# A change to a kernel

A Trainium2 kernel in Tile for eight cores. Each change is traced through the code before it is run; then its result is given, and at the end why.

## The reference

~~~python
import jax, jax.numpy as jnp
from jax import lax
import numpy as np
D_MODEL = 1024
BATCH = 1
SEQ = 512
DEPTH = 2
CHUNK = 64
N_MIXERS = 2
FOX_HEADS = 16
FOX_HEAD_DIM = D_MODEL // FOX_HEADS
FOX_Q_BLOCK = 128
FOX_IN = 3 * D_MODEL + FOX_HEADS
GLA_HEADS = 4
GLA_KEY_DIM = D_MODEL // 2
GLA_VAL_DIM = D_MODEL
GLA_DK = GLA_KEY_DIM // GLA_HEADS
GLA_DV = GLA_VAL_DIM // GLA_HEADS
GLA_GATE_RANK = 16
GLA_GATE_TAU = 16.0
GLA_IN = 2 * GLA_KEY_DIM + GLA_VAL_DIM + GLA_GATE_RANK + GLA_VAL_DIM
D_FF = 4 * D_MODEL
EPS = 1e-6
N_FOX_LAYERS = (DEPTH + 1) // 2
N_GLA_LAYERS = DEPTH // 2
kernel_name = 'fox_gla_hybrid_trunk'
def rms_norm(x, g):
    xf = x.astype(jnp.float32)
    y = xf * lax.rsqrt(jnp.mean(xf * xf, axis=-1, keepdims=True) + EPS)
    return (y * g.astype(jnp.float32)).astype(x.dtype)
def fox_mixer(h, w_in, b_f, w_out):
    B, S, _ = h.shape
    H, HD, QB = FOX_HEADS, FOX_HEAD_DIM, FOX_Q_BLOCK
    proj = h @ w_in
    q, k, v, f_logit = jnp.split(proj, [D_MODEL, 2 * D_MODEL, 3 * D_MODEL], axis=-1)
    q = q.reshape(B, S, H, HD)
    k = k.reshape(B, S, H, HD)
    v = v.reshape(B, S, H, HD)
    log_f = jax.nn.log_sigmoid((f_logit + b_f).astype(jnp.float32))
    c = jnp.cumsum(log_f, axis=1).transpose(0, 2, 1)
    nqb = S // QB
    q_blocks = q.reshape(B, nqb, QB, H, HD).transpose(1, 0, 3, 2, 4)
    cq_blocks = c.reshape(B, H, nqb, QB).transpose(2, 0, 1, 3)
    t_blocks = jnp.arange(S).reshape(nqb, QB)
    k_pos = jnp.arange(S)
    scale = HD ** -0.5
    def block(args):
        qb, cqb, tb = args
        logits = jnp.einsum('bhqd,bshd->bhqs', qb, k).astype(jnp.float32) * scale
        logits = logits + cqb[..., :, None] - c[:, :, None, :]
        mask = k_pos[None, :] <= tb[:, None]
        logits = jnp.where(mask, logits, -jnp.inf)
        p = jax.nn.softmax(logits, axis=-1)
        return jnp.einsum('bhqs,bshd->bqhd', p.astype(v.dtype), v)
    o = lax.map(block, (q_blocks, cq_blocks, t_blocks))
    o = o.transpose(1, 0, 2, 3, 4).reshape(B, S, D_MODEL)
    return o @ w_out
def gla_mixer(h, w_in, w_gate_up, b_gate, g_norm, w_out):
    B, S, _ = h.shape
    H, DK, DV, C = GLA_HEADS, GLA_DK, GLA_DV, CHUNK
    n = S // C
    proj = h @ w_in
    splits = [GLA_KEY_DIM, 2 * GLA_KEY_DIM, 2 * GLA_KEY_DIM + GLA_VAL_DIM,
              2 * GLA_KEY_DIM + GLA_VAL_DIM + GLA_GATE_RANK]
    q, k, v, z_lr, r = jnp.split(proj, splits, axis=-1)
    g = jax.nn.log_sigmoid((z_lr @ w_gate_up + b_gate).astype(jnp.float32)) / GLA_GATE_TAU
    def to_chunks(t, d):
        return t.astype(jnp.float32).reshape(B, n, C, H, d).transpose(1, 0, 3, 2, 4)
    qc = to_chunks(q, DK) * (DK ** -0.5)
    kc = to_chunks(k, DK)
    vc = to_chunks(v, DV)
    bc = jnp.cumsum(to_chunks(g, DK), axis=3)
    causal = jnp.tril(jnp.ones((C, C), dtype=bool))
    def step(state, inp):
        qj, kj, vj, bj = inp
        diff = bj[:, :, :, None, :] - bj[:, :, None, :, :]
        decay = jnp.exp(jnp.where(causal[:, :, None], diff, -jnp.inf))
        attn = jnp.einsum('bhtk,bhsk,bhtsk->bhts', qj, kj, decay)
        o = jnp.einsum('bhts,bhsv->bhtv', attn, vj) + \
            jnp.einsum('bhtk,bhkv->bhtv', qj * jnp.exp(bj), state)
        b_last = bj[:, :, -1, :]
        k_dec = kj * jnp.exp(b_last[:, :, None, :] - bj)
        state = state * jnp.exp(b_last)[..., None] + jnp.einsum('bhsk,bhsv->bhkv', k_dec, vj)
        return state, o
    state0 = jnp.zeros((B, H, DK, DV), jnp.float32)
    _, o = lax.scan(step, state0, (qc, kc, vc, bc))
    o = o.transpose(1, 0, 3, 2, 4).reshape(B, S, H, DV)
    o = o * lax.rsqrt(jnp.mean(o * o, axis=-1, keepdims=True) + EPS) * g_norm.astype(jnp.float32)
    o = o * jax.nn.silu(r.astype(jnp.float32)).reshape(B, S, H, DV)
    return o.reshape(B, S, D_MODEL).astype(h.dtype) @ w_out
def sqrelu_mlp(h, w_up, w_down):
    return jnp.square(jax.nn.relu(h @ w_up)) @ w_down
def setup_float32(seed: int = 0) -> dict:
    key = jax.random.key(0)
    ks = jax.random.split(key, 14)
    D = D_MODEL
    nrm = jax.random.normal
    x = nrm(ks[0], (BATCH, SEQ, D), jnp.float32)
    fox_w_in = nrm(ks[1], (N_FOX_LAYERS, D, FOX_IN), jnp.float32) * D ** -0.5
    fox_b_f = jax.random.uniform(ks[2], (N_FOX_LAYERS, FOX_HEADS), jnp.float32, 0.0, 3.0)
    fox_w_out = nrm(ks[3], (N_FOX_LAYERS, D, D), jnp.float32) * D ** -0.5
    gla_w_in = nrm(ks[4], (N_GLA_LAYERS, D, GLA_IN), jnp.float32) * D ** -0.5
    gla_w_gate_up = nrm(ks[5], (N_GLA_LAYERS, GLA_GATE_RANK, GLA_KEY_DIM), jnp.float32) * GLA_GATE_RANK ** -0.5
    gla_b_gate = 0.1 * nrm(ks[6], (N_GLA_LAYERS, GLA_KEY_DIM), jnp.float32)
    gla_norm_g = 1.0 + 0.05 * nrm(ks[7], (N_GLA_LAYERS, GLA_DV), jnp.float32)
    gla_w_out = nrm(ks[8], (N_GLA_LAYERS, GLA_VAL_DIM, D), jnp.float32) * GLA_VAL_DIM ** -0.5
    mlp_w_up = nrm(ks[9], (DEPTH, D, D_FF), jnp.float32) * D ** -0.5
    mlp_w_down = nrm(ks[10], (DEPTH, D_FF, D), jnp.float32) * D_FF ** -0.5
    norm_mix_g = 1.0 + 0.05 * nrm(ks[11], (DEPTH, D), jnp.float32)
    norm_mlp_g = 1.0 + 0.05 * nrm(ks[12], (DEPTH, D), jnp.float32)
    norm_final_g = 1.0 + 0.05 * nrm(ks[13], (D,), jnp.float32)
    return {'x': x, 'fox_w_in': fox_w_in, 'fox_b_f': fox_b_f, 'fox_w_out': fox_w_out,
            'gla_w_in': gla_w_in, 'gla_w_gate_up': gla_w_gate_up, 'gla_b_gate': gla_b_gate,
            'gla_norm_g': gla_norm_g, 'gla_w_out': gla_w_out,
            'mlp_w_up': mlp_w_up, 'mlp_w_down': mlp_w_down,
            'norm_mix_g': norm_mix_g, 'norm_mlp_g': norm_mlp_g, 'norm_final_g': norm_final_g}
def reference_float32(x, fox_w_in, fox_b_f, fox_w_out, gla_w_in, gla_w_gate_up, gla_b_gate,
              gla_norm_g, gla_w_out, mlp_w_up, mlp_w_down, norm_mix_g, norm_mlp_g,
              norm_final_g):
    h = x
    for i in range(DEPTH):
        j = i // N_MIXERS
        hn = rms_norm(h, norm_mix_g[i])
        if i % N_MIXERS == 0:
            h = h + fox_mixer(hn, fox_w_in[j], fox_b_f[j], fox_w_out[j])
        else:
            h = h + gla_mixer(hn, gla_w_in[j], gla_w_gate_up[j], gla_b_gate[j],
                              gla_norm_g[j], gla_w_out[j])
        h = h + sqrelu_mlp(rms_norm(h, norm_mlp_g[i]), mlp_w_up[i], mlp_w_down[i])
    return rms_norm(h, norm_final_g)
_drawn_inputs = setup_float32
def setup_float32(seed=0):
    import zlib
    import numpy as np
    out = dict(_drawn_inputs(seed))
    spreads = {}
    factors = {'gla_b_gate': 2.983, 'gla_norm_g': 3.142}
    for name, (base, spread) in spreads.items():
        noise = np.random.default_rng([zlib.crc32(name.encode()), seed]).standard_normal(out[name].shape)
        drawn = base * np.exp(spread * noise) if base else spread * noise
        out[name] = __import__('jax').numpy.asarray(drawn.astype(out[name].dtype))
    for name, factor in factors.items():
        out[name] = (out[name] * factor).astype(out[name].dtype)
    return out
def setup_inputs():
    return {k: jnp.asarray(v).astype(jnp.bfloat16) for k, v in setup_float32(0).items()}
def reference(**inputs):
    out = reference_float32(**{k: v.astype(jnp.float32) for k, v in inputs.items()})
    return jax.tree.map(lambda v: v.astype(jnp.bfloat16), out)
~~~

## The kernel

This version passes the check below. Parts that the changes do not touch are left out, as marked.

~~~python
import numpy as np
from concourse import mybir
import concourse.bass as bass
AF = mybir.ActivationFunctionType
OP = mybir.AluOpType
AX = mybir.AxisListType
BF = mybir.dt.bfloat16
F32 = mybir.dt.float32
U16 = mybir.dt.uint16
D = 1024
KT = 8
NCH = 4
T = 128
TC = 16
EPS = 1e-6
NEG = -1.0e30
ALL = ("core_a", "core_b", "hbm")
INF = 1e9
def input_shard_spec():
    return {
        "fox_b_f": (None, ALL),
        "fox_w_out": (None, ALL, None),
        "gla_w_gate_up": (None, None, ("core_a", "core_b")),
        "gla_b_gate": (None, ("core_a", "core_b")),
        "gla_norm_g": (None, "hbm"),
        "gla_w_out": (None, ALL, None),
# ... lines 27 to 29 left out
def _const_table():
    p = np.arange(128)[:, None]
    f = np.arange(128)[None, :]
    ident = (p == f).astype(np.float32)
    mqk = np.where(f <= p, 0.0, NEG).astype(np.float32)
    mkq = np.where(p <= f, 0.0, NEG).astype(np.float32)
    gmask = ((f >= p) & (f // 64 == p // 64)).astype(np.float32)
    pair = ((p % 16 == f % 16) & (p // 32 == f // 32)).astype(np.float32)
    stack = (p % 16 == np.arange(16)[None, :]).astype(np.float32)
# ... lines 39 to 43 left out
    tab = np.ascontiguousarray(np.concatenate([ident, stack, nm, mqk, mkq, pair, gmask], axis=1))
    return (tab.view(np.uint32) >> 16).astype(np.uint16)
class _Op:
    def __init__(self, alts, out, ins, after=None):
        self.alts, self.out, self.ins, self.after = alts, out, ins, after
# ... lines 49 to 53 left out
def _cost(eng, meth, out, ins):
    n = max([_n(out)] + ([_n(ins[0])] if meth == "tensor_reduce" else []))
# ... lines 56 to 62 left out
class _Eng:
    def __init__(self, name, eng):
        self.name, self.eng = name, eng
    def __getattr__(self, meth):
        def call(*a, **k):
            aps = [v for v in list(a) + list(k.values()) if hasattr(v, "tensor")]
            fn = getattr(self.eng, meth)
            out = aps[0]
            ins = aps[1:]
            return _Op([(self.name, lambda: fn(*a, **k), _cost(self.name, meth, out, ins))], out, ins)
# ... lines 73 to 76 left out
class _Wait:
    def __init__(self, flag):
        self.flag = flag
# ... lines 80 to 82 left out
class _Sched:
    def __init__(self, psum):
        self.clk = {e: 0.5 for e in ("pe", "act", "dve", "pool", "sp")}
        self.ready, self.used, self.owner = {}, {}, {}
        self.flags, self.live = set(), []
# ... lines 88 to 101 left out
    def est1(self, alt, op):
        eng = alt[0]
        t = self.clk[eng]
        for a in op.ins:
# ... lines 106 to 112 left out
    def est(self, item):
        if isinstance(item, _Wait):
            return -1.0 if item.flag in self.flags else INF
# ... lines 116 to 119 left out
            for a in item.need:
                t = max(t, self.dep("pe", a))
            return t
        if isinstance(item, list):
            return max(self.est1(o.alts[0], o) for o in item)
        return min(self.est1(a, item) for a in item.alts)
    def emit(self, op):
        alt = min(op.alts, key=lambda a: self.est1(a, op) + a[2])
        eng, fn, cost = alt
        if eng == "pe" and self.clk["pe"] < 6.0:
            cost *= 1.6
# ... lines 131 to 137 stand in the diff
        if op.after is not None:
            self.dma = max(self.dma, e + 0.25) + 0.73
            e = self.dma + op.after
            self.owner[k] = "dma"
        else:
            self.owner[k] = eng
        self.ready[k] = max(e, self.ready.get(k, 0.0))
    def free(self, *tiles):
        for t in tiles:
            k = t[:].tensor.name
            b = self.held.pop(k)
            self.banks[b] = max(self.used.get(k, {"x": 0.0}).values()) + 0.15
    def do(self, item):
        if isinstance(item, _Wait):
# ... lines 152 to 182 left out
def kernel(tc, ins, outs):
    nc = tc.nc
    ET = mybir.EngineType
    with tc.manual_schedule(engines={ET.PE, ET.Activation, ET.DVE, ET.Pool, ET.SP}):
        _body(tc, nc, ins, outs)
def _body(tc, nc, ins, outs):
    out = outs[0]
    x = ins["x"]
    pe, dve, act, sp, pool = nc.tensor, nc.vector, nc.scalar, nc.sync, nc.gpsimd
    P_, V_, A_, G_ = _Eng("pe", pe), _Eng("dve", dve), _Eng("act", act), _Eng("pool", pool)
    SYNC = mybir.DependencyInfo(mybir.DependencyClass.Sync, mybir.DependencyReason.DATA)
# ... lines 194 to 197 left out
    def mul(o, i, s):
        n = _n(o)
        more = [s] if hasattr(s, "tensor") else []
        return _Op([("act", lambda: act.mul(o, i, s), 0.075 + n * 0.00083),
                    ("dve", lambda: dve.tensor_scalar(o, i, s, None, OP.mult), 0.07 + n * 0.00104)], o, [i] + more)
# ... lines 203 to 209 left out
    E_ = _Either()
    tab = _const_table()
    NTAB = tab.shape[1]
    tab_d = nc.inline_tensor(tab, name="ctab")
    NA = 146
    sb = tc.sbuf_pool(name="sb", bufs=1)
    ps = tc.psum_pool(name="ps", bufs=1)
    with sb as sb, ps as ps:
        sd = _Sched(ps)
        def bank(shape, dt, name, *need):
            return _Bank(shape, dt, name, list(need))
        xs = sb.tile([T, D], BF, name="xs")
        sp.dma_start(out=xs[:], in_=x[0, 0:T, :])
        pid = sp.partition_id()
        act.preload_act_table_set("natural_log_exp_and_others")
        ctab = sb.tile([128, NTAB], U16, name="ctab_sb")
        act.dma_start(out=ctab[:, 0:NA], in_=tab_d[:, 0:NA])
        gl = sb.tile([16, 128], BF, name="gl")
        act.dma_start(out=gl[:], in_=ins["norm_mix_g"].rearrange("l (k p) -> (l k) p", p=128))
        wi = ins["fox_w_in"]
        wfq = [sb.tile([128, KT, 128], BF, name=f"wfq{j}") for j in range(3)]
        wfr = sb.tile([128, KT, 2], BF, name="wfr")
        xo = sb.tile([TC, NCH, D], BF, name="xo")
        def load_fox(j):
            sp.dma_start(out=wfq[j][:], in_=wi[0, :, bass.ds(pid * 128 + j * D, 128)].rearrange("(k p) c -> p k c", p=128))
        load_fox(2)
        sp.dma_start(out=xo[:], in_=x[0].rearrange("(c r t) d -> r t c d", c=NCH, t=TC)[bass.ds(pid, 1), :, :, :].squeeze(0))
        load_fox(0)
        load_fox(1)
        sp.dma_start(out=wfr[:], in_=wi[0, :, bass.ds(pid * 2 + 3 * D, 2)].rearrange("(k p) c -> p k c", p=128))
        bf2 = sb.tile([1, 2], BF, name="bf2")
        sp.dma_start(out=bf2[:], in_=ins["fox_b_f"][:, :])
        sp.dma_start(out=ctab[:, NA:], in_=tab_d[:, NA:])
        glb = sb.tile([25, 128], BF, name="glb")
        sp.dma_start(out=glb[0:16, :], in_=ins["norm_mlp_g"].rearrange("l (k p) -> (l k) p", p=128))
# ... lines 245 to 252 stand in the diff
                paced.append(d)
            if t:
                sd.ready[dst.tensor.name] = t
        wfo = sb.tile([128, D], BF, name="wfo")
        load(wfo[:], ins["fox_w_out"][0, :, :], 12.0)
# ... lines 258 to 270 stand in the diff
        wz = sb.tile([128, KT, 16], BF, name="wz")
# ... lines 272 to 288 stand in the diff
        mkq = cb16(NA + 128, 128)
        pairm = cb16(NA + 256, 128)
        gmask = sb.tile([128, 128], U16, name="gmask")
        rst = sb.tile([128, 128], F32, name="rst")
        onesb = sb.tile([128, 128], BF, name="onesb")
        onesf = sb.tile([128, 128], F32, name="onesf")
        epst = sb.tile([128, 1], F32, name="epst")
        wfp = sb.tile([128, KT, 128], BF, name="wfp")
        bfr = sb.tile([1, 128], BF, name="bfr")
        qa = [[sb.tile([128, T], BF, name=f"qa{h}{c}") for c in range(NCH)] for h in range(2)]
        ka = [[sb.tile([128, T], BF, name=f"ka{h}{c}") for c in range(NCH)] for h in range(2)]
        vx = [sb.tile([128, 3, 64], BF, name=f"vx{c}") for c in range(NCH)]
        mz = [sb.tile([128, 128], BF, name=f"mz{c}") for c in range(NCH)]
        at = [sb.tile([128, 128], BF, name=f"at{c}") for c in range(NCH)]
        kz = [sb.tile([128, 2, 128], BF, name=f"kz{c}") for c in range(NCH)]
        fc = [sb.tile([128, T], F32, name=f"fc{c}") for c in range(NCH)]
        gT = sb.tile([128, 16], F32, name="gT")
        gT2 = sb.tile([128, 25], F32, name="gT2")
        fb = sb.tile([128, 2], F32, name="fb")
        gb = sb.tile([128, 1], F32, name="gb")
        wc = sb.tile([128, KT, 128], BF, name="wc")
        wzT = sb.tile([16, KT, 128], BF, name="wzT")
        S = sb.tile([128, 128], F32, name="S")
# ... lines 312 to 318 stand in the diff
        hn0 = sb.tile([128, KT, T], BF, name="hn0")
        hres = [sb.tile([128, KT, TC], F32, name=f"h{c}") for c in range(NCH)]
        PW = 1026
        parts, recvs, mys, alls = {}, {}, {}, {}
        for b in range(4):
            for c in range(NCH):
                recvs[b, c] = recvs[0, c] if b == 3 else sb.tile([128, PW if b == 2 else D], BF, name=f"recv{b}{c}")
        for b in range(5):
            for c in range(0 if b else 1, NCH):
                mys[b, c] = sb.tile([128, KT, TC], BF, name=f"my{b}{c}")
                alls[b, c] = sb.tile([128, KT, 128] if b == 4 else [128, 8, KT, TC], BF, name=f"all{b}{c}")
        so = [t[:] for (b, c), t in recvs.items() if b < 3] + [t[:] for t in alls.values()]
        GCOL = {1: (gT2, 0), 2: (gT, 8), 3: (gT2, 8), 4: (gT2, 16)}
        for c in range(NCH):
            for h, (b, mb) in enumerate(((64, 96), (96, 64))):
# ... lines 334 to 338 left out
            pool.memset(F(mz[c][:]), 0.0)
# ... lines 340 to 346 left out
        with tc.collective(replica_groups=[list(range(8))], shared_outs=so, sems=36) as cc:
            sems = list(cc.sems)
            def xchg(dst, src, **kw):
                def fire():
                    s = sems.pop(0)
                    inc = cc.remote_dma_broadcast_einops(dst, src, remote_sem=s, **kw)
                    cc.wait_inc(s, inc, acquire=[dst])
                return _Op([("pool", fire, 0.1)], dst, [src], after=0.35)
            def setup():
                pw = yield bank([128, T], F32, "pw")
                while sd.clk["pe"] < 9.0:
                    yield P_.matmul(pw[:], onesb[:], onesb[:], start=True, stop=True)
                sd.free(pw)
            def gains():
                pgl = yield bank([128, 16], BF, "pgl", gl[:])
                yield P_.transpose(pgl[:], gl[:], ident[0:16, 0:16])
# ... lines 363 to 369 stand in the diff
                pbf = yield bank([128, 1], F32, "pbf", bfr[:])
                yield P_.matmul(pbf[:], bfr[:], onesb[0:1, 0:1], start=True, stop=True)
                yield V_.tensor_copy(fb[:, 0:1], pbf[:])
                yield V_.tensor_scalar(fb[:, 1:2], pbf[:], -1.0, None, OP.mult)
                sd.free(pbf)
                sd.flags.add("fconst")
            def gains2():
                pgl = yield bank([128, 25], BF, "pgl2", glb[:])
                yield P_.transpose(pgl[:], glb[:], ident[0:25, 0:25])
                yield V_.tensor_copy(gT2[:], pgl[:])
                sd.free(pgl)
                yield V_.tensor_copy(gmask[:], cb16(NA + 384, 128))
            def own():
                N = NCH * TC
                px = yield bank([128, KT, N], BF, "pown", xo[:])
                for k in range(KT):
                    yield [P_.transpose(px[:, k, c * TC:(c + 1) * TC], xo[:, c, k * 128:(k + 1) * 128],
                                        ident[0:TC, 0:TC]) for c in range(NCH)]
                sq0 = sb.tile([128, KT, N], BF, name="sq0")
                yield A_.activation(sq0[:], px[:], AF.Square)
                hg0 = sb.tile([128, KT, N], F32, name="hg0")
                yield V_.tensor_tensor(hg0[:], px[:], gT[:, 0:8].unsqueeze(2).to_broadcast([128, KT, N]), OP.mult)
                ps0 = yield bank([128, N], F32, "ps0", sq0[:])
                yield [P_.matmul(ps0[:], onesb[:], sq0[:, k, :], start=(k == 0), stop=(k == KT - 1)) for k in range(KT)]
                rs0 = sb.tile([128, N], F32, name="rs0")
                yield A_.activation(rs0[:], ps0[:], AF.Ln, bias=epst[:], scale=1.0 / D)
                sd.free(ps0)
# ... lines 397 to 413 stand in the diff
                    pw = yield bank([128, 4, 128], F32, "pwc", wzT[:])
                    yield [P_.matmul(pw[:, k, :], wzT[:, q * 4 + k, :], gu[:], start=True, stop=True) for k in range(4)]
                    yield copy(wc[:, q * 4:(q + 1) * 4, :], pw[:])
                    sd.free(pw)
                pb = yield bank([128, 1], F32, "pgb", gub[:])
                yield P_.matmul(pb[:], gub[:], onesb[0:1, 0:1], start=True, stop=True)
                yield V_.tensor_copy(gb[:], pb[:])
                sd.free(pb)
                sd.flags.add("gconst")
            def pre():
                a = sb.tile([128, 1], F32, name="ssa")
                b = sb.tile([128, 1], F32, name="ssb")
                sq = tmp(0, "sqa", [128, 512], BF, "ls")
                sv = tmp(0, "sqb", [128, 512], BF, "gmn")
                yield A_.activation(sq[:], xs[:, 0:512], AF.Square, accum_out=a[:])
                yield V_.scalar_tensor_tensor(sv[:], xs[:, 512:1024], 1.0, xs[:, 512:1024], OP.mult, OP.mult, accum_out=b[:])
                yield V_.tensor_tensor(a[:], a[:], b[:], OP.add)
                yield A_.activation(a[:], a[:], AF.Ln, bias=epst[:], scale=1.0 / D)
                yield A_.activation(a[:], a[:], AF.Exp, scale=-0.5)
                px = yield bank([128, KT, T], BF, "px", a[:])
# ... lines 434 to 440 stand in the diff
                                       gT[:, 4:8].unsqueeze(2).to_broadcast([128, 4, T]), OP.mult)
                sd.free(px)
                sd.flags.add(("hn", 0))
            def boundary(b, c, stage):
                p0 = sd.cur.prio
                sd.cur.prio = (-1, c)
# ... lines 447 to 453 stand in the diff
                    l1 = tmp(c, "l1", [128, 1], F32)
                    yield A_.activation(l1[:], pq[:], AF.Ln, bias=epst[:], scale=1.0 / 256)
# ... lines 456 to 462 stand in the diff
                pr = yield bank([128, KT, TC], F32, f"pr{b}{c}", rv[:], sk)
                yield [P_.matmul(pr[:, k, :], rv[:, k * 128:(k + 1) * 128], sk, start=True, stop=True) for k in range(KT)]
                h = hres[c]
                yield V_.tensor_tensor(h[:], pr[:], h[:], OP.add)
                sd.free(pr)
                gt, g0 = GCOL[b + 1]
                gain = gt[:, g0:g0 + 8].unsqueeze(2).to_broadcast([128, KT, TC])
                my = mys[b + 1, c]
                if b in (0, 2):
                    yield V_.tensor_tensor(my[:], h[:], gain, OP.mult)
                    sd.spawn(rownorm(c), (stage, c))
                else:
                    sq = tmp(c, "sq", [128, KT, TC], BF)
                    yield V_.tensor_tensor(sq[:], h[:], h[:], OP.mult)
                    hg = tmp(c, "hg", [128, KT, TC], F32)
                    yield E_.tensor_tensor(hg[:], h[:], gain, OP.mult)
                    pss = yield bank([128, TC], F32, f"pss{b}{c}", sq[:])
                    yield [P_.matmul(pss[:], onesb[:], sq[:, k, :], start=(k == 0), stop=(k == KT - 1)) for k in range(KT)]
                    rs = tmp(c, "rs", [128, TC], F32)
                    yield A_.activation(rs[:], pss[:], AF.Ln, bias=epst[:], scale=1.0 / D)
                    sd.free(pss)
                    yield A_.activation(rs[:], rs[:], AF.Exp, scale=-0.5)
# ... lines 485 to 491 stand in the diff
                    yield xchg(alls[4, c][:], ft[:].rearrange_multi_partition("(k t) d -> k t d", k=8), repeat="R k t d -> S (R t) k d")
                else:
                    yield xchg(alls[b + 1, c][:], my[:], repeat="R p k t -> S p R k t")
                sd.cur.prio = (stage, c)
            def rownorm(c):
                sq = tmp(c, "sq", [128, KT, TC], BF)
                yield E_.tensor_tensor(sq[:], hres[c][:], hres[c][:], OP.mult)
                pss = yield bank([128, TC], F32, f"prn{c}", sq[:])
                yield [P_.matmul(pss[:], onesb[:], sq[:, k, :], start=(k == 0), stop=(k == KT - 1)) for k in range(KT)]
                rs = tmp(c, "rs", [128, TC], F32)
# ... lines 502 to 508 stand in the diff
                return parts[b, c]
            def out_proj(b, c, lhs, w):
                pt = new_part(b, c)
                n = len(lhs)
                for hf in range(2):
                    po = yield bank([128, 512], F32, f"po{b}{c}{hf}", lhs[-1])
                    for f in range(n):
                        yield P_.matmul(po[:], lhs[f], w(f, hf), start=(f == 0), stop=(f == n - 1))
                    sd.spawn(evac(b, c, hf, po), sd.cur.prio)
                yield _Wait(("ev", b, c, 0))
                yield _Wait(("ev", b, c, 1))
            def evac(b, c, hf, po):
                yield copy(parts[b, c][:, hf * 512:(hf + 1) * 512], po[:])
                sd.free(po)
                sd.flags.add(("ev", b, c, hf))
            R = slice(64, 99)
            def fchain(c, pf):
                a = tmp(c, "fa", [128, T], F32, "rr")
                mn = tmp(c, "fmn", [128, T], F32, "bb")
                yield A_.activation(a[R, :], pf[R, :], AF.Abs, bias=fb[R, 0:1])
                yield A_.activation(mn[R, :], pf[R, :], AF.Relu, bias=fb[R, 1:2], scale=-1.0)
                sd.free(pf)
                yield A_.activation(a[R, :], a[R, :], AF.Exp, scale=-1.0)
                yield A_.activation(a[R, :], a[R, :], AF.Ln, bias=1.0)
                yield E_.tensor_tensor(a[R, :], a[R, :], mn[R, :], OP.add)
                if c:
                    yield _Wait(("c", c - 1))
                cn = fc[c]
                yield V_.tensor_tensor_scan(cn[R, :], onesf[R, :], a[R, :],
                                            0.0 if c == 0 else fc[c - 1][R, T - 1:T], OP.mult, OP.add)
                sd.flags.add(("c", c))
                hi = tmp(c, "fhi", [128, T], BF, "km")
                yield E_.tensor_copy(hi[R, :], cn[R, :])
                t1 = tmp(c, "ft1", [128, T], F32, "bc")
                yield V_.scalar_tensor_tensor(t1[R, :], hi[R, :], nm1[R, :], cn[R, :], OP.mult, OP.add)
                mid = tmp(c, "fmid", [128, T], BF, "qm")
                yield E_.tensor_copy(mid[R, :], t1[R, :])
                for h, b in ((0, 64), (1, 96)):
                    r = slice(b, b + 3)
                    yield V_.scalar_tensor_tensor(ka[h][c][r, :], mid[r, :], nm2[r, :], t1[r, :], OP.mult, OP.add)
                sd.flags.add(("f", c))
            def pass1(c, h, mb):
                s1 = yield bank([128, 4, T], F32, f"s1{c}{h}", qa[h][c][:], ka[h][c][:])
# ... lines 552 to 558 stand in the diff
            def pass2(c, h, pT):
                s2 = yield bank([128, 4, T], F32, f"s2{c}{h}", qa[h][c][:])
# ... lines 561 to 567 stand in the diff
            def fox(c):
                hn = alls[0, c] if c else hn0
                rhs = (lambda k: hn[:, :, k, :]) if c else (lambda k: hn[:, k, :])
                pr = sd.cur.prio
                yield _Wait(("hn", c))
                for j in (2, 0, 1):
                    pj = yield bank([128, T], F32, f"pj{c}{j}", hn[:], wfq[j][:])
                    yield [P_.matmul(pj[:], wfq[j][:, k, :], rhs(k), start=(k == 0), stop=(k == KT - 1))
                           for k in range(KT)]
                    sd.spawn(qkv(c, j, pj), pr)
                    if j == 2:
                        yield _Wait("fconst")
                        pf = yield bank([128, T], F32, f"pff{c}", hn[:], wfp[:])
                        yield [P_.matmul(pf[:], wfp[:, k, :], rhs(k), start=(k == 0), stop=(k == KT - 1))
                               for k in range(KT)]
                        sd.spawn(fchain(c, pf), (-1, c))
                for j in range(3):
                    yield _Wait(("qkv", c, j))
                yield _Wait(("f", c))
                if c:
                    yield _Wait(("kv", c - 1))
                sd.flags.add(("kv", c))
                for h, mb in ((0, 96), (1, 64)):
                    sd.spawn(pass1(c, h, mb), pr)
# ... lines 592 to 598 stand in the diff
                pts = [tmp(c, f"pT{h}", [128, 4, T], BF, "ls" if h == 0 else "gmn") for h in range(2)]
                for h in range(2):
                    sd.spawn(pass2(c, h, pts[h]), pr)
                yield _Wait(("p2", c, 0))
                yield _Wait(("p2", c, 1))
                po = yield bank([128, 2, T], F32, f"pav{c}", pts[0][:], pts[1][:])
                yield [P_.matmul(po[:, h, :], vx[kt][:, h:h + 2, :], pts[h][:, kt, :], start=(kt == 0), stop=(kt == c))
                       for h in range(2) for kt in range(c + 1)]
                den = tmp(c, "den", [128, T], F32, "eq")
                yield A_.activation(den[0:64, :], po[64:128, 0, :], AF.Ln)
                yield A_.activation(den[64:128, :], po[0:64, 1, :], AF.Ln)
                yield A_.activation(den[:], den[:], AF.Exp, scale=-1.0)
                oT = tmp(c, "oT", [128, T], BF, "y")
                yield V_.tensor_tensor(oT[0:64, :], po[0:64, 0, :], den[0:64, :], OP.mult)
                yield V_.tensor_tensor(oT[64:128, :], po[64:128, 1, :], den[64:128, :], OP.mult)
                sd.free(po)
                yield from out_proj(0, c, [oT[:]], lambda f, hf: wfo[:, hf * 512:(hf + 1) * 512])
            def qkv(c, j, pj):
                if j == 2:
                    vT = tmp(c, "vT", [128, T], BF)
# ... lines 619 to 625 stand in the diff
                    for h in range(2):
                        src = pj[h * 64:(h + 1) * 64, :]
                        yield (mul(qa[h][c][0:64, :], src, 0.125) if j == 0 else copy(ka[h][c][0:64, :], src))
                    sd.free(pj)
                sd.flags.add(("qkv", c, j))
            def relu2(c, q, pu, u2):
                r = tmp(c, f"relu{q}", [128, 2, T], BF, ("rr", "bb")[q])
                yield A_.activation(r[:], pu[:], AF.Relu)
                sd.free(pu)
                yield V_.tensor_tensor(u2[:], r[:], r[:], OP.mult)
                sd.flags.add(("u", sd.cur.tag))
            def mlp(l, c):
                hn = alls[1 + 2 * l, c]
                us, ws = [], []
                for q in range(2):
                    pu = yield bank([128, 2, T], F32, f"pu{l}{c}{q}", hn[:], wup[l][1][:])
                    for f in range(2):
                        ff = 2 * q + f
                        yield [P_.matmul(pu[:, f, :], wup[l][k // 4][:, k % 4, ff * 128:(ff + 1) * 128], hn[:, :, k, :],
                                         start=(k == 0), stop=(k == KT - 1)) for k in range(KT)]
# ... lines 646 to 648 left out
                for q in range(2):
                    yield _Wait(("u", l, c, q))
                yield from out_proj(1 + 2 * l, c, us, lambda f, hf: wdn[l][f // 2][:, f % 2, hf * 512:(hf + 1) * 512])
            def relu2(l, c, q, pu, u2):
# ... lines 653 to 655 left out
                yield V_.tensor_tensor(u2[:], r[:], r[:], OP.mult)
                sd.flags.add(("u", l, c, q))
            GT = {}
            def gate(c, pg):
# ... lines 660 to 662 left out
                yield V_.tensor_scalar(mn[:, 0, :], pg[:, 0, :], gb[:], 0.0, OP.add, OP.min)
                yield A_.activation(ls[:, 0, :], ls[:, 0, :], AF.Exp, scale=-1.0)
                yield A_.activation(ls[:, 0, :], ls[:, 0, :], AF.Ln, bias=1.0)
                yield E_.tensor_tensor(ls[:, 0, :], mn[:, 0, :], ls[:, 0, :], OP.subtract)
                bb = tmp(c, "bb", [128, 2, 64], F32)
                yield V_.tensor_tensor_scan(bb[:].rearrange("p a b -> p (a b)"), rst[:], ls[:, 0, :], 0.0, OP.mult, OP.add)
                bc = tmp(c, "bc", [128, 2, 64], F32)
                yield E_.tensor_tensor(bc[:], bb[:], bb[:, :, 31:32].to_broadcast([128, 2, 64]), OP.subtract)
                yield E_.tensor_scalar(bc[:], bc[:], 1280.0, -1280.0, OP.min, OP.max)
# ... lines 672 to 680 left out
                sd.flags.add(("gate", c))
            def silu(c, pg):
# ... lines 683 to 686 left out
                yield V_.tensor_scalar(mn[:], pg[:], 0.0, None, OP.min)
                yield V_.tensor_copy(rr[:], pg[:])
                sd.free(pg)
                yield A_.activation(ls[:], ls[:], AF.Exp, scale=-1.0)
                yield A_.activation(ls[:], ls[:], AF.Ln, bias=1.0)
                yield E_.tensor_tensor(ls[:], mn[:], ls[:], OP.subtract)
                sr = tmp(c, "mr2", [128, T], F32, "sr")
                yield A_.activation(sr[:], ls[:], AF.Exp)
                yield E_.tensor_tensor(sr[:], rr[:], sr[:], OP.mult)
                GT["sr", c] = sr
                sd.flags.add(("silu", c))
            def gv(c, pv0):
                vT = tmp(c, "vT", [128, T], BF)
# ... lines 700 to 706 stand in the diff
                GT["v", c] = v
                sd.flags.add(("gv", c))
            def gla(c):
                hn = alls[2, c]
                pr = sd.cur.prio
                def proj(name, w, bt=None):
                    pj = yield bank([128, 2, T] if bt else [128, T], F32, f"{name}{c}", hn[:], w[:])
                    yield [P_.matmul(pj[:, 0, :] if bt else pj[:], w[:, k, :], hn[:, :, k, :],
                                     start=(k == 0), stop=(k == KT - 1)) for k in range(KT)]
                    return pj
                yield _Wait("gconst")
                pg = yield from proj("pgg", wc, True)
                sd.spawn(gate_free(c, pg), (-1, c))
                pk0 = yield from proj("pgk", wg[1])
                pq0 = yield from proj("pgq", wg[0])
                pv0 = yield from proj("pgv0", wg[3])
                sd.spawn(gv(c, pv0), pr)
                prr = yield from proj("pgr", wg[2])
                sd.spawn(silu(c, prr), pr)
                yield _Wait(("gate", c))
                eq, ek, ee = GT[c]
                km = tmp(c, "km", [128, T], BF)
                yield V_.tensor_tensor(km[:], pk0[:], ek[:], OP.mult)
                sd.free(pk0)
                qm = tmp(c, "qm", [128, T], BF)
                yield V_.scalar_tensor_tensor(qm[:], pq0[:], float(128 ** -0.5), eq[:], OP.mult, OP.mult)
                sd.free(pq0)
# ... lines 734 to 740 stand in the diff
                kv = yield bank([128, 2, 128], F32, f"kv{c}", kz[c][:])
                for j in range(2):
                    yield P_.matmul(kv[:, j, :], kz[c][:, j, :], v[:], start=True, stop=True)
                sd.spawn(intra(c, km, qm), pr)
                if c:
                    yield _Wait(("S", c - 1))
                sms = []
                for j in range(2):
                    if c == 0 and j == 0:
                        yield A_.mul(S[:], kv[:, j, :], ee[:, 2, j:j + 1])
                        continue
                    sm = tmp(c, f"sm{j}", [128, 128], BF)
                    yield E_.tensor_scalar(sm[:], S[:], ee[:, 0, j:j + 1], None, OP.mult)
# ... lines 754 to 758 left out
                    yield V_.scalar_tensor_tensor(S[:], S[:], ee[:, 1, j:j + 1], kvs[:], OP.mult, OP.add)
                sd.free(kv)
                sd.flags.add(("S", c))
                yield _Wait(("intra", c))
                yield _Wait(("silu", c))
                sr = GT["sr", c]
                po = yield bank([128, T], F32, f"pgo{c}", at[c][:], sms[-1][1][:])
                yield P_.matmul(po[:], v[:], at[c][:], start=True, stop=False, skip_group_check=True)
                for j, sm in sms:
                    yield P_.matmul(po[:, j * 64:(j + 1) * 64], sm[:], qm[:, j * 64:(j + 1) * 64], start=False,
                                    stop=(j == 1), skip_group_check=True)
                y = tmp(c, "y", [128, T], BF)
                yield V_.scalar_tensor_tensor(y[:], po[:], gT2[:, 24:25], sr[:], OP.mult, OP.mult)
                sd.spawn(sumsq(c, po), (-1, c))
                yield from out_proj(2, c, [y[:]], lambda f, hf: wgo[:, hf * 512:(hf + 1) * 512])
                yield _Wait(("ss", c))
# ... lines 775 to 782 left out
            def intra(c, km, qm):
                pa = yield bank([128, 128], F32, f"pa{c}", km[:], qm[:])
                yield P_.matmul(pa[:], km[:], qm[:], start=True, stop=True)
                yield V_.copy_predicated(at[c][:], gmask[:], pa[:])
                sd.free(pa)
                sd.flags.add(("intra", c))
            def sumsq(c, po):
                o2 = tmp(c, "o2", [128, T], BF)
                yield A_.activation(o2[:], po[:], AF.Square)
                sd.free(po)
                pt = new_part(2, c)
                pss = yield bank([128, 1], F32, f"pgss{c}", o2[:])
                yield P_.matmul(pss[:], o2[:], onesb[:, 0:1], start=True, stop=True)
                yield V_.tensor_copy(pt[:, D:D + 1], pss[:])
                yield V_.scalar_tensor_tensor(pt[:, D + 1:D + 2], pss[:], 1.0, pt[:, D:D + 1], OP.mult, OP.subtract)
                sd.free(pss)
# ... lines 799 to 804 stand in the diff
                yield from gla(c)
                yield from boundary(2, c, 3)
                yield from mlp(1, c)
                yield from boundary(3, c, 4)
                a = alls[4, c]
# ... lines 810 to 817 stand in the diff
            sd.spawn(pre(), (-3, 1))
            sd.spawn(own(), (-2, 0))
            for c in range(NCH):
                sd.spawn(chunk(c), (0, c))
            sd.spawn(gains2(), (6, 0))
            sd.spawn(gateconst(), (6, 1))
            sd.spawn(setup(), (9, 0))
            sd.run()
~~~

## The check

Each version is built for the chip and then run in the instruction-level simulator with its race detector on. The run must end, and the outputs must be finite and agree with the reference within bounds. A version can fail by a data race, a semaphore race, a deadlock, NaN or inf, wrong values, a read of memory that it has not written, or a refusal by the build. The simulator fills memory that was never written with NaN and refuses most reads of bytes that still belong to an earlier tile. Tile gives a tile its slot at its first write; tiles of one tag take their slots in the order in which the code first writes them, while other ready work may be reordered; a deadlock over slots is found when the kernel is built. The race detector takes semaphore waits and drains, with what follows from them, as order. Queue order serves between TensorE's matmuls and transposes, except in the row-tile case below; on another engine it does not order a compute instruction's write after an earlier compute instruction's read, whatever the distance. It also counts as data races, when nothing orders them, two engines on one PSUM bank and 32-partition quadrant, reads included; two matmuls from different row tiles of one tiling mode into one bank and quadrant; and two Pool instructions in which different Q7 cores both read or both write the same 16 partitions, the cores being counted from each operand's start partition. A wait on an engine's compute instruction covers its earlier compute instructions. Most reads of SBUF or PSUM bytes last written under another tensor's name are refused, padding included.

## Change 1, to the kernel above

~~~diff
--- before.py
+++ after.py
@@ -131,7 +131,7 @@
         s = self.est1(alt, op)
         e = s + cost
         self.clk[eng] = e
-        fn()
+        op.res = fn()
         for a in op.ins + [op.out]:
             self.used.setdefault(self.key(a), {})[eng] = e
         k = self.key(op.out)
@@ -245,8 +245,10 @@
         sp.dma_start(out=glb[16:24, :], in_=ins["norm_final_g"].rearrange("(k p) -> k p", p=128))
         sp.dma_start(out=glb[24:25, :], in_=ins["gla_norm_g"][:, :])
         paced = []
-        def load(dst, src, t=None, big=True):
+        def load(dst, src, t=None, big=True, hold=None):
             d = sp.dma_start(out=dst, in_=src)
+            if hold is not None:
+                tc.add_manual_dep(d.ins, hold.ins.name, SYNC, reason="first exchanges go ahead of the weights")
             if big:
                 if len(paced) >= 2:
                     tc.add_manual_dep(d.ins, paced[-2].ins.name, SYNC, reason="pace the weight loads")
@@ -258,13 +260,13 @@
         wup = [[sb.tile([128, 4, 512], BF, name=f"wup{l}{q}") for q in range(2)] for l in range(2)]
         wdn = [[sb.tile([128, 2, D], BF, name=f"wdn{l}{q}") for q in range(2)] for l in range(2)]
         def load_mlp(l, t):
+            hold, t = (t, 13.0) if l == 0 else (None, t)
             u = ins["mlp_w_up"][l, :, :].rearrange("(k p) c -> p k c", p=128)
             d = ins["mlp_w_down"][l, :, :].rearrange("(k p) c -> p k c", p=128)
             for q in range(2):
-                load(wup[l][q][:], u[:, q * 4:(q + 1) * 4, :], t + 1.6 * q)
+                load(wup[l][q][:], u[:, q * 4:(q + 1) * 4, :], t + 1.6 * q, hold=hold)
             for q in range(2):
                 load(wdn[l][q][:], d[:, q * 2:(q + 1) * 2, :], t + 3.2 + 1.6 * q)
-        load_mlp(0, 17.0)
         gi = ins["gla_w_in"]
         headi = pid // 2
         wg = [sb.tile([128, KT, 128], BF, name=f"wg{j}") for j in range(4)]
@@ -272,17 +274,19 @@
         gu = sb.tile([16, 128], BF, name="gu")
         gub = sb.tile([1, 128], BF, name="gub")
         wgo = sb.tile([128, D], BF, name="wgo")
-        load(wz[:], gi[0, :, 2048:2064].rearrange("(k p) c -> p k c", p=128), 24.0, False)
-        load(gu[:], ins["gla_w_gate_up"][0, :, :], 24.5, False)
-        load(gub[:], ins["gla_b_gate"][:, :], 25.0, False)
-        for i, (j, off) in enumerate([(2, pid * 128 + 2064), (3, pid * 128 + 1024), (0, headi * 128), (1, headi * 128 + 512)]):
-            load(wg[j][:], gi[0, :, bass.ds(off, 128)].rearrange("(k p) c -> p k c", p=128), 27.0 + 1.5 * i)
-        load(wgo[:], ins["gla_w_out"][0, :, :], 33.0)
-        load_mlp(1, 35.0)
+        def loads(hold):
+            load_mlp(0, hold)
+            load(wz[:], gi[0, :, 2048:2064].rearrange("(k p) c -> p k c", p=128), 20.0, False)
+            load(gu[:], ins["gla_w_gate_up"][0, :, :], 20.0, False)
+            load(gub[:], ins["gla_b_gate"][:, :], 20.5, False)
+            for i, (j, off) in enumerate([(1, headi * 128 + 512), (0, headi * 128), (3, pid * 128 + 1024), (2, pid * 128 + 2064)]):
+                load(wg[j][:], gi[0, :, bass.ds(off, 128)].rearrange("(k p) c -> p k c", p=128), 22.0 + 1.6 * i)
+            load(wgo[:], ins["gla_w_out"][0, :, :], 28.0)
+            load_mlp(1, 30.0)
         F = lambda a: a.bitcast(F32)
         cb16 = lambda o, n: ctab[:, o:o + n].bitcast(BF)
-        ident = sb.tile([128, 128], BF, name="ident")
-        stack = sb.tile([128, 16], BF, name="stack")
+        ident = cb16(0, 128)
+        stack = cb16(128, 16)
         nm = sb.tile([128, 2], F32, name="nm")
         nm1, nm2 = nm[:, 0:1], nm[:, 1:2]
         mqk = cb16(NA, 128)
@@ -312,7 +316,6 @@
         sk2 = [sb.tile([128, TC], BF, name=f"sk2{c}") for c in range(NCH)]
         pool.memset(onesb[:], 1.0)
         pool.memset(epst[:], EPS)
-        dve.tensor_copy(ident[:], cb16(0, 128))
         pool.memset(bfr[:], 0.0)
         pool.memset(F(wfp[:]), 0.0)
         pool.memset(onesf[:], 1.0)
@@ -363,7 +366,6 @@
                 yield V_.tensor_copy(gT[:, 0:16], pgl[:])
                 sd.free(pgl)
                 yield V_.tensor_copy(nm[:], cb16(144, 2))
-                yield V_.tensor_copy(stack[:], cb16(128, 16))
                 for h, b in ((0, 64), (1, 96)):
                     yield V_.tensor_copy(wfp[:, :, b:b + 3], wfr[:, :, h:h + 1].to_broadcast([128, KT, 3]))
                     yield V_.tensor_copy(bfr[:, b:b + 3], bf2[:, h:h + 1].to_broadcast([1, 3]))
@@ -397,17 +399,21 @@
                 yield A_.activation(rs0[:], rs0[:], AF.Exp, scale=-0.5)
                 for c in range(1, NCH):
                     cs = slice(c * TC, (c + 1) * TC)
-                    yield V_.tensor_tensor(mys[0, c][:], hg0[:, :, cs], rs0[:, cs].unsqueeze(1).to_broadcast([128, KT, TC]),
-                                           OP.mult)
+                    op = V_.tensor_tensor(mys[0, c][:], hg0[:, :, cs], rs0[:, cs].unsqueeze(1).to_broadcast([128, KT, TC]),
+                                          OP.mult)
+                    yield op
                     yield xchg(alls[0, c][:], mys[0, c][:], repeat="R p k t -> S p R k t")
                     sd.flags.add(("hn", c))
+                loads(op.res)
+                sd.flags.add("loaded")
                 sd.cur.prio = (6, 0)
                 for c in range(NCH):
                     yield copy(hres[c][:], px[:, :, c * TC:(c + 1) * TC])
                 sd.free(px)
             def gateconst():
+                yield _Wait("loaded")
                 pt = yield bank([16, KT, 128], BF, "pwz", wz[:])
-                yield [P_.transpose(pt[:, k, :], wz[:, k, :], ident[:]) for k in range(KT)]
+                yield [P_.transpose(pt[:, k, :], wz[:, k, :], ident) for k in range(KT)]
                 yield copy(wzT[:], pt[:])
                 sd.free(pt)
                 for q in range(2):
@@ -434,7 +440,7 @@
                 for q in range(2):
                     qs = slice(q * 512, (q + 1) * 512)
                     yield V_.tensor_scalar(xs[:, qs], xs[:, qs], a[:], None, OP.mult)
-                    yield [P_.transpose(px[:, k, :], xs[:, k * 128:(k + 1) * 128], ident[:]) for k in range(q * 4, q * 4 + 4)]
+                    yield [P_.transpose(px[:, k, :], xs[:, k * 128:(k + 1) * 128], ident) for k in range(q * 4, q * 4 + 4)]
                 for k in range(4):
                     yield A_.mul(hn0[:, k, :], px[:, k, :], gT[:, k:k + 1])
                 yield V_.tensor_tensor(hn0[:, 4:8, :], px[:, 4:8, :],
@@ -447,7 +453,7 @@
                 w = PW if b == 2 else D
                 rv = recvs[b, c]
                 yield xchg(rv[:], parts[b, c][:, 0:w], rearrange="R (S t) e -> S (R t) e")
-                sk = stack[:]
+                sk = stack
                 if b == 2:
                     pq = yield bank([128, 1], F32, f"pq{c}", rv[:])
                     yield [P_.matmul(pq[:], pairm, rv[:, D + j:D + j + 1], start=(j == 0), stop=(j == 1)) for j in range(2)]
@@ -456,7 +462,7 @@
                     sd.free(pq)
                     yield A_.activation(l1[:], l1[:], AF.Exp, scale=-0.5)
                     sk = tmp(c, "sk", [128, TC], BF)
-                    yield V_.tensor_scalar(sk[:], stack[:], l1[:], None, OP.mult)
+                    yield V_.tensor_scalar(sk[:], stack, l1[:], None, OP.mult)
                     sk = sk[:]
                 elif b != 0:
                     sk = sk2[c][:]
@@ -485,7 +491,7 @@
                     yield V_.tensor_tensor(my[:], hg[:], rs[:].unsqueeze(1).to_broadcast([128, KT, TC]), OP.mult)
                 if b == 3:
                     pf = yield bank([128, 128], BF, f"pf{c}", my[:])
-                    yield P_.transpose(pf[:], my[:].rearrange("p k t -> p (k t)"), ident[:])
+                    yield P_.transpose(pf[:], my[:].rearrange("p k t -> p (k t)"), ident)
                     ft = tmp(c, "ft", [128, 128], BF)
                     yield copy(ft[:], pf[:])
                     sd.free(pf)
@@ -502,7 +508,7 @@
                 yield A_.activation(rs[:], pss[:], AF.Ln, bias=epst[:], scale=1.0 / D)
                 sd.free(pss)
                 yield A_.activation(rs[:], rs[:], AF.Exp, scale=-1.0)
-                yield E_.tensor_tensor(sk2[c][:], rs[:], stack[:], OP.mult)
+                yield E_.tensor_tensor(sk2[c][:], rs[:], stack, OP.mult)
             def new_part(b, c):
                 if (b, c) not in parts:
                     parts[b, c] = sb.tile([128, PW], BF, name=f"part{b}{c}", tag=f"part{c}")
@@ -552,7 +558,7 @@
                 for kt in range(c):
                     yield P_.matmul(s1[:, kt, :], qa[h][c][:], ka[h][kt][:], start=True, stop=True, skip_group_check=True)
                 yield [P_.matmul(s1[:, c, :], qa[h][c][:], ka[h][c][:], start=True, stop=False, skip_group_check=True),
-                       P_.matmul(s1[:, c, :], ident[:], mqk, start=False, stop=True, skip_group_check=True)]
+                       P_.matmul(s1[:, c, :], ident, mqk, start=False, stop=True, skip_group_check=True)]
                 yield V_.tensor_reduce(mz[c][:, mb:mb + 1], s1[:, 0:c + 1, :], AX.XY, OP.max, negate=True)
                 sd.free(s1)
                 sd.flags.add(("p1", c, h))
@@ -561,7 +567,7 @@
                 for kt in range(c):
                     yield P_.matmul(s2[:, kt, :], ka[h][kt][:], qa[h][c][:], start=True, stop=True, skip_group_check=True)
                 yield [P_.matmul(s2[:, c, :], ka[h][c][:], qa[h][c][:], start=True, stop=False, skip_group_check=True),
-                       P_.matmul(s2[:, c, :], ident[:], mkq, start=False, stop=True, skip_group_check=True)]
+                       P_.matmul(s2[:, c, :], ident, mkq, start=False, stop=True, skip_group_check=True)]
                 yield A_.activation(pT[:, 0:c + 1, :], s2[:, 0:c + 1, :], AF.Exp)
                 sd.free(s2)
                 sd.flags.add(("p2", c, h))
@@ -592,7 +598,7 @@
                 yield _Wait(("p1", c, 0))
                 yield _Wait(("p1", c, 1))
                 pm = yield bank([128, T], F32, f"pm{c}", mz[c][:])
-                yield P_.matmul(pm[:], mz[c][:], ident[:], start=True, stop=True)
+                yield P_.matmul(pm[:], mz[c][:], ident, start=True, stop=True)
                 yield copy(qa[0][c][96:97, :], pm[96:97, :])
                 yield copy(qa[1][c][64:65, :], pm[64:65, :])
                 sd.free(pm)
@@ -619,7 +625,7 @@
                     yield copy(vT[:], pj[:])
                     sd.free(pj)
                     pv = yield bank([128, T], BF, f"pv{c}", vT[:])
-                    yield P_.transpose(pv[:], vT[:], ident[:])
+                    yield P_.transpose(pv[:], vT[:], ident)
                     yield copy(vx[c][:, 0:3:2, :], pv[:].rearrange("p (h d) -> p h d", h=2))
                     sd.free(pv)
                 else:
@@ -700,7 +706,7 @@
                 yield copy(vT[:], pv0[:])
                 sd.free(pv0)
                 pv = yield bank([128, T], BF, f"pgv{c}", vT[:])
-                yield P_.transpose(pv[:], vT[:], ident[:])
+                yield P_.transpose(pv[:], vT[:], ident)
                 v = tmp(c, "gv", [128, 128], BF)
                 yield copy(v[:], pv[:])
                 sd.free(pv)
@@ -734,7 +740,7 @@
                 yield _Wait(("gv", c))
                 v = GT["v", c]
                 pk = yield bank([128, 128], BF, f"pk{c}", km[:])
-                yield P_.transpose(pk[:], km[:], ident[:])
+                yield P_.transpose(pk[:], km[:], ident)
                 yield A_.copy(kz[c][0:64, 0, :], pk[0:64, :])
                 yield V_.tensor_copy(kz[c][64:128, 1, :], pk[64:128, :])
                 sd.free(pk)
@@ -799,6 +805,7 @@
                 sd.flags.add(("ss", c))
             def chunk(c):
                 yield from fox(c)
+                yield _Wait("loaded")
                 yield from boundary(0, c, 1)
                 yield from mlp(0, c)
                 yield from boundary(1, c, 2)
@@ -810,8 +817,8 @@
                 o = out[0, c * T:(c + 1) * T, :]
                 yield _Op([("sp", lambda: sp.dma_start(out=o, in_=a[:].rearrange("p k d -> p (k d)")), 0.4)],
                           o, [a[:]])
-            for t, v in ((xs, 2.6), (wfq[2], 4.8), (xo, 5.1), (wfq[0], 6.3), (wfq[1], 7.8), (wfr, 8.5), (gl, 3.5),
-                         (ident, 2.2), (bf2, 8.0), (onesb, 0.3), (glb, 10.0), (mys[1, 0], 0.0)):
+            for t, v in ((xs, 2.6), (wfq[2], 5.2), (xo, 5.6), (wfq[0], 7.0), (wfq[1], 8.4), (wfr, 8.9), (gl, 3.5),
+                         (ctab, 2.9), (bf2, 9.0), (onesb, 0.3), (glb, 10.0), (mys[1, 0], 0.0)):
                 sd.ready[t[:].tensor.name] = v
             sd.clk["pool"] = 3.0
             sd.spawn(gains(), (-3, 0))
~~~

### Trace

1. The diff, in order.
   - `emit` stores `op.res = fn()`.
   - `load` gains `hold`, a manual Sync dependency from the DMA to another instruction.
   - `load_mlp(0, …)` takes the hold in place of `t` and uses 13.0; only its `wup` loads carry the hold.
   - The loads of `wup`, `wdn`, `wz`, `gu`, `gub`, `wg`, `wgo` move into `loads(hold)`; `wg` order becomes 1, 0, 3, 2 and the estimates change.
   - `ident` and `stack` become views of `ctab`, columns 0–127 and 128–143; their tiles and two DVE copies go.
   - `own` keeps the last DVE op, calls `loads(op.res)` and sets `"loaded"`.
   - `gateconst` and `chunk` wait on `"loaded"`.
   - `ident[:]` becomes `ident`, likewise `stack`.
   - The `sd.ready` estimates change.

2. Does `op.res` hold an instruction when `loads` reads it? `_Eng.call` builds `lambda: fn(*a, **k)`, so `fn()` returns the engine call's value. `own` yields `op` and goes on to `xchg` for the same c; it passes the yield only after the scheduler has handled the item. Trips run c = 1, 2, 3; after c = 3, `op` is the write of `mys[0, 3]`. `_Op.__init__` uses ordinary attributes, and no printed line forbids another. `hold.ins.name` takes the form that `paced[-2].ins.name` takes on a DMA result; that a DVE call returns the same wrapper is the natural reading, not a printed fact.

3. Python of `load_mlp`: `hold, t = (t, 13.0) if l == 0 else (None, t)` parses as a choice between two pairs. With l = 0, hold is the DVE instruction and t = 13.0; the estimates are 13.0, 14.6, then 16.2, 17.8 for `wdn`. With l = 1, hold is None and t = 30.0. `sd.ready` therefore receives numbers, never an instruction.

4. Can the hold form a cycle? The SP queue stops at `wup[0][0]` until DVE finishes `mys[0, 3]`. That op needs `hg0` and `rs0`, which need `xo`, `gT` (from `gl`), `onesb`, `epst` and `ident`. `xo` comes from an SP DMA issued far earlier; `gl` and `ctab[:, 0:NA]` come from the ACT queue; the others are Pool memsets or computed. DVE is FIFO, so everything emitted to it before this op matters as well: `fconst` work reads `wfr` and `bf2`, `gains2` reads `glb` and `ctab[:, NA:]`, all sent on SP ahead of the hold. No reader of a held weight can precede it, by step 5. The `paced` edges point only to earlier DMAs. The graph has no backward edge.

5. Who reads the moved weights, and can a read be emitted before its load? `wz`, `gu`, `gub`: `gateconst` begins with `_Wait("loaded")`. `wup`, `wdn`: `mlp` is reached only after `yield _Wait("loaded")` in `chunk`. `wg`, `wgo`: `gla` comes later in the same generator. `fox` uses `wfo`, `wfq`, `wfp`; `load(wfo[:], …)` stays at its former place, outside `loads`. `est` gives INF while the flag is absent, and the flag is set directly after `loads` returns, so each read is recorded after its write and Tile adds the wait.

6. Can the scheduler stall on `"loaded"`? `own` waits for no flag; it needs two banks, `pown` and `ps0`. Chunk 0 may run fox meanwhile, and chunks 1 to 3 stop at `_Wait(("hn", c))`, whose flags `own` sets itself. When chunk 0 reaches the new wait its fox has passed both `evac` flags, and `evac` frees `po` before setting its flag, so the waiting chunk holds no output bank. `own` keeps `px` past the flag, then copies `hres` and frees it, with no dependence on a chunk. The wait ends.

7. Are the views written before use? `ctab[:, 0:NA]`, NA = 146, is written by `act.dma_start` at the start, under the name `ctab`. `ident` reads columns 0–127, `stack` 128–143, `nm` 144–145. The second DMA writes 146 upward, disjoint. In bytes, ident spans 0–255 and stack 256–287 of each row, so both starts are bf16-aligned. The removed copies held the waits between the ACT DMA and PE's reads of `ident` and `stack`; PE now reads the DMA's destination directly and Tile attaches the DMA's completion to it. The table is never rewritten, so no write-after-read hazard arises.

8. Operand rules: the PE takes bf16 stationary and moving operands from SBUF. `mqk` was already a `cb16` view used as a moving operand beside `ident`, and dim 0 of the view still steps one row. `ident[0:16, 0:16]`, `ident[0:TC, 0:TC]` and `ident[0:25, 0:25]` are slices of an access pattern. `stack` as DVE or Pool input starts at partition 0, like `rs`, so there is no quadrant mismatch. No PSUM shape or row tile changes.

9. Emission order without flags: `gT2` is read in `boundary(0, c)` and written by `gains2`, at priority (6, 0). Its `glb` estimate is 10.0, unchanged. Chunk 0 needs `wfq[1]` at 8.4, `fchain`, two softmax passes, the out projection and an exchange, all before its first `gT2` read; the estimates move later by about 0.6, which widens the gap. `gT` is copied by `gains` from `gl` at 3.5, with ctab at 2.9 below that, and first read by `pre` after a square, Ln, Exp and transposes. `hres` copies follow `loads`, which yields nothing and so delays them by no estimated time. The selection rule in `run` is left out, so this rests on margin.

10. `wg` mapping: pairs (1, headi*128+512), (0, headi*128), (3, pid*128+1024), (2, pid*128+2064) match the old pairs. `loads` now runs inside `tc.collective`; plain `sp.dma_start` is already used there for the output, though without a `pid` offset. Space falls by the `ident` and `stack` tiles. Exchange count, hence `sems=36`, is unchanged.

11. Weighing: no fault was found. The riskiest new accesses are the late weight reads, closed by `yield _Wait("loaded")` in `chunk` and `gateconst`. What remains open is the unprinted schedule order and register-offset DMAs inside the collective. The forecast is that this version passes.

Verdict before the run: it passes the check (chance of passing: 83 in 100).

### Result

The version passed the check.

## Why change 1 passed

A near version produced NaN or inf:

~~~text
concourse.bass_interp.WorkerFailure: Worker process crashed during simulation: 1 (exit code 1), 2 (exit code 1), 3 (exit code 1), 4 (exit code 1), 5 (exit code 1), 6 (exit code 1), 7 (exit code 1), 8 (exit code 1)
Worker 1 raised bass_rust.NonfiniteError: pwz_318 has 16384 nan elements, 100%
(The other workers' errors are in this exception's `raised`, and on stderr.)
~~~

From that version to this one:

~~~diff
--- before.py
+++ after.py
@@ -406,4 +406,5 @@
                     sd.flags.add(("hn", c))
                 loads(op.res)
+                sd.flags.add("loaded")
                 sd.cur.prio = (6, 0)
                 for c in range(NCH):
@@ -411,4 +412,5 @@
                 sd.free(px)
             def gateconst():
+                yield _Wait("loaded")
                 pt = yield bank([16, KT, 128], BF, "pwz", wz[:])
                 yield [P_.transpose(pt[:, k, :], wz[:, k, :], ident) for k in range(KT)]
@@ -804,4 +806,5 @@
             def chunk(c):
                 yield from fox(c)
+                yield _Wait("loaded")
                 yield from boundary(0, c, 1)
                 yield from mlp(0, c)
~~~

The riskiest move puts the DMA writes of `wz`, `gu`, `gub`, `wup`, `wdn`, `wg` and `wgo` inside `loads(op.res)`, which `own` calls only after its third exchange. Tile takes dependencies from the order in which the code issues accesses. A read issued before its load has no earlier write to wait for.

`sd.flags.add("loaded")` follows `loads` directly. `gateconst` opens with `yield _Wait("loaded")`, and each chunk yields the same wait before `boundary(0, c, 1)`. `est` returns `INF` while the flag is absent, so the later weight reads are issued after their writes.

The near version lacks these three lines. Its message, `pwz_318 has 16384 nan elements, 100%`, fits a transpose of a wholly unwritten `wz`: `pwz` is `[16, KT, 128]`, or 16 × 8 × 128 = 16384 elements, all NaN. Low priority (6, 1) did not hold `gateconst` back. Likely `wz` then had no ready estimate, though the lookup is left out.

The rule comes from the code and the simulator's NaN fill. The near run shows only the `wz` read; the chunk wait's own necessity is not run. The version before the change was protected by loading `wz` before any generator was spawned.

On a chip. No chip run of this version is shown, and a pass in the simulator leaves that open.

The trace in hindsight. The forecast was right. Step 5 decided it: it placed the reads of `wz`, `gu`, `gub` behind the flag in `gateconst`, and those of `wup`, `wdn`, `wg`, `wgo` behind the one in `chunk`.

Step 9 does not prove "first read by `pre` after a square, Ln, Exp and transposes": `own` also reads `gT[:, 0:8]` for `hg0`, after only transposes and a Square. The printed priorities and estimates, 2.6 for `xs` against 5.6 for `xo`, favour `pre`, but the selection rule is left out. The conclusion survives. Step 7's "under the name `ctab`" gives the variable; the tile is named `ctab_sb`, and both views read that same tile.

The numbers recount: 13.0, 14.6, 16.2, 17.8; bytes 0–255 and 256–287; four `wg` pairs unchanged.

Step 2 guessed the DVE result's type, and step 9's margin rested on the left-out `run`. The pass settles both for this schedule, and the doubt about offset DMAs inside the collective.

To carry over. When loads move from straight-line code into a generator whose issue order a scheduler chooses, check that every generator reading those tiles waits for a flag set after the loads; a low priority or a time estimate does not order the read.
